# A change to a kernel

A Trainium2 kernel in Tile. Each change is traced through the code before it is run; then its result is given, and at the end why.

## The inputs

From the reference program:

~~~python
D_MODEL = 2048
BATCH = 1
SEQ = 256
DEPTH = 2
N_MIXERS = 4
HEAD_DIM = 128
N_HEADS = D_MODEL // HEAD_DIM
N_KV_HEADS = 4
GROUP = N_HEADS // N_KV_HEADS
INNER = N_HEADS * HEAD_DIM
KV_WIDTH = N_KV_HEADS * HEAD_DIM
IDX_HEADS = 16
IDX_DIM = 64
DSA_TOPK = 256
MOBA_BLOCK = 256
MOBA_TOPK = 3
RET_HEADS = 8
RET_QK_DIM = D_MODEL // RET_HEADS
RET_V_DIM = 2 * RET_QK_DIM
RET_INNER = RET_HEADS * RET_V_DIM
RET_CHUNK = 128
Q_BLOCK = 128
ROPE_THETA = 10000.0
EPS = 1e-6
NEG = -1e30
A_WIDTHS = (INNER, KV_WIDTH, KV_WIDTH, INNER, IDX_HEADS * IDX_DIM, IDX_DIM, IDX_HEADS)
B_WIDTHS = (INNER, KV_WIDTH, KV_WIDTH, INNER)
C_WIDTHS = (RET_HEADS * RET_QK_DIM, RET_HEADS * RET_QK_DIM, RET_INNER, RET_INNER)
D_WIDTHS = (INNER, INNER, INNER, INNER, N_HEADS)
DEPTH_2 = 1
N_MEM = 256
MIX_W = D_MODEL // 2
GLA_HEADS = 4
GLA_DV = MIX_W // GLA_HEADS
GLA_DK = GLA_DV // 2
GLA_RANK = 16
GLA_TAU = 16.0
GLA_CHUNK = 64
SB_HEADS = 8
SB_DH = MIX_W // SB_HEADS
SB_BLOCK = 128
def setup_inputs(seed=0):
    out = dict(first_inputs(seed))
    for name, value in second_inputs(seed + 1).items():
        if name != "x":
            out[name + "_2"] = value
    return out
def setup_inputs(seed=0):
    import zlib
    import numpy as np
    out = dict(_drawn_inputs(seed))
    spreads = {}
    factors = {'a_q_norm': 8.0,
     'a_k_norm': 8.0,
     'b_norm': 8.0,
     'b_q_norm': 8.0,
     'b_k_norm': 8.0,
     'attn_norm_2': 9.866,
     'gla_b_a_2': 4.2,
     'gla_out_norm_2': 64.0,
     'sb_q_norm_2': 200.0,
     'sb_k_norm_2': 200.0,
     'mem_norm_2': 108.352,
     'mem_q_norm_2': 26.526,
     'mem_k_norm_2': 94.482,
     'ffn_norm_2': 32.421}
    for name, (base, spread) in spreads.items():
        noise = np.random.default_rng([zlib.crc32(name.encode()), seed]).standard_normal(out[name].shape)
        drawn = base * np.exp(spread * noise) if base else spread * noise
        out[name] = __import__('jax').numpy.asarray(drawn.astype(out[name].dtype))
    for name, factor in factors.items():
        out[name] = (out[name] * factor).astype(out[name].dtype)
    return out
~~~

## The kernel

This version passes the check below. Parts that the changes do not touch are left out, as marked.

~~~python
from contextlib import ExitStack
import numpy as np
import concourse.bass as bass
import concourse.tile as tile
from concourse import mybir
from concourse._compat import with_exitstack
F32 = mybir.dt.float32
F32R = mybir.dt.float32r
I32 = mybir.dt.int32
AF = mybir.ActivationFunctionType
OP = mybir.AluOpType
AX = mybir.AxisListType
P = 128
T = 256
NT = 2
D = 2048
KG = 2
EPS = 1e-6
NEG = -1e30
C_ID, C_COS, C_SIN, C_COS6, C_SIN6, C_CB = 0, 128, 384, 640, 768, 896
C_A = 1152
C_STRICT, C_NLATER, C_NONES, C_CUM, C_SFX, C_GM, C_IND = 0, 128, 256, 384, 512, 640, 768
C_B = 770
@with_exitstack
def two_blocks_kernel(ctx: ExitStack, tc: tile.TileContext, x_t, x_n, mem_t, mem_n, wa_in, wa_out,
                      wb_in, wb_out, w2_in, w_kv, w_br_gla, w_br_sb, w_br_mem, w_o, w_gu, w_down,
                      gcol, grow, w2b, const_a, const_b, out):
    nc = tc.nc
    cp = ctx.enter_context(tc.tile_pool(name="cp", bufs=1))
    wp = ctx.enter_context(tc.tile_pool(name="wp", bufs=1))
    up = ctx.enter_context(tc.tile_pool(name="up", bufs=1))
    pl = ctx.enter_context(tc.tile_pool(name="pl", bufs=4, space=bass.MemoryType.PSUM))
    pt = ctx.enter_context(tc.tile_pool(name="pt", bufs=2, space=bass.MemoryType.PSUM))
    pa = ctx.enter_context(tc.tile_pool(name="pa", bufs=2, space=bass.MemoryType.PSUM))
    def lin_ps():
        return pl.tile([P, 512], F32, name="lin")
    def tp_ps():
        return pt.tile([P, 512], F32, name="tp")
    def at_ps():
        return pa.tile([P, 512], F32, name="at")
    X = cp.tile([P, NT, D], F32, name="X")
    gc = cp.tile([P, 80], F32, name="gc")
    cid = cp.tile([P, P], F32, name="cid")
    neghalf = cp.tile([P, 16], F32, name="neghalf")
    nc.gpsimd.dma_start(gc, gcol)
    nc.gpsimd.dma_start(cid, const_a[:, C_ID:C_ID + P])
    nc.vector.memset(neghalf, -0.5)
    def unit(i):
        return up.tile([P, 2, 8, T], F32R, name=f"u{i}")
    def sl(t, n=P):
        return slice(t * n, t * n + n)
    def piece(w, k0, c0, n):
        raw = wp.tile([P, KG, 512], F32, name="raw", bufs=5)
        hi = wp.tile([P, KG, 512], F32R, name="hi", bufs=3)
        lo = wp.tile([P, KG, 512], F32R, name="lo", bufs=3)
        nc.sync.dma_start(raw[:, :, :n],
                          w[k0 * P:(k0 + KG) * P, c0:c0 + n].rearrange("(k p) n -> p k n", p=P))
        nc.scalar.copy(hi[:, :, :n], raw[:, :, :n])
        nc.vector.tensor_sub(lo[:, :, :n], raw[:, :, :n], hi[:, :, :n].bitcast(F32))
        return hi, lo
    def linear(units, w, c0, n, k0=0, nk=16, hook=None):
        ps = [lin_ps() for _ in range(NT)]
        for g in range(nk // KG):
            if hook is not None:
                hook(g * KG)
            hi, lo = piece(w, k0 + g * KG, c0, n)
            for j in range(KG):
                kt = g * KG + j
                u, s = units[kt // 8], kt % 8
                for t in range(NT):
                    xh, xl = u[:, 0, s, sl(t)], u[:, 1, s, sl(t)]
                    nc.tensor.matmul(ps[t][:, :n], xh, hi[:, j, :n], start=(kt == 0), stop=False)
                    nc.tensor.matmul(ps[t][:, :n], xh, lo[:, j, :n], start=False, stop=False)
                    nc.tensor.matmul(ps[t][:, :n], xl, hi[:, j, :n], start=False, stop=(kt == nk - 1))
        return ps
    def split(u, s0, n, cols, src):
        hi = u[:, 0, s0:s0 + n, cols]
        nc.scalar.copy(hi, src)
        nc.vector.tensor_sub(u[:, 1, s0:s0 + n, cols], src, hi.bitcast(F32))
    def split_gain(u, s, cols, src, g):
        hi = u[:, 0, s, cols]
        nc.scalar.activation(hi, src, AF.Copy, scale=g)
        nc.vector.scalar_tensor_tensor(u[:, 1, s, cols], src, g, hi.bitcast(F32),
                                       op0=OP.mult, op1=OP.subtract)
    def transposes(src, n=4):
        ps = tp_ps()
        for i in range(n):
            nc.tensor.transpose(ps[:, sl(i)], src[:, sl(i)], cid)
        return ps
    def split_t(units, kt0, t, src):
        ps = transposes(src)
        split(units[kt0 // 8], kt0 % 8, 4, sl(t), ps.rearrange("p (k q) -> p k q", k=4))
    def split_t_gain(units, kt0, t, src, gi):
        ps = transposes(src)
        for i in range(4):
            kt = kt0 + i
            split_gain(units[kt // 8], kt % 8, sl(t), ps[:, sl(i)], gc[:, gi * 16 + kt:gi * 16 + kt + 1])
    def power(pool, dst, src, scale, n, tag):
        v = pool.tile([P, 16], F32, name=f"v_{tag}", tag="pv", bufs=4)
        nc.vector.tensor_scalar(v[:, :n], src, scale, EPS, op0=OP.mult, op1=OP.add)
        nc.gpsimd.tensor_tensor(dst, v[:, :n], neghalf[:, :n], op=OP.pow)
    def square_sum(pool, src, w, dst):
        scr = pool.tile([P, 512], F32, name="scr")
        nc.scalar.activation(scr[:, :w], src, AF.Square, accum_out=dst)
    def layer_rstd(pool, ss, name):
        r = cp.tile([P, NT], F32, name=name)
        m = pool.tile([P, NT], F32, name="m_" + name)
        nc.vector.reduce_sum(out=m, in_=ss, axis=AX.X)
        power(pool, r, m, 1.0 / D, NT, name)
        return r
    def out_proj(pool, units, w, gi, next_units, name, k0=0, nk=16):
        ss = cp.tile([P, NT, 4], F32, name="ss_" + name)
        for c in range(4):
            cs = sl(c, 512)
            ps = linear(units, w, c * 512, 512, nk=nk)
            for t in range(NT):
                nc.vector.tensor_add(X[:, t, cs], ps[t], X[:, t, cs])
                split_t_gain(next_units, 4 * c, t, X[:, t, cs], gi)
                square_sum(pool, X[:, t, cs], 512, ss[:, t, c:c + 1])
        return layer_rstd(pool, ss, "r_" + name)
    def hv(ap, h):
        return ap.rearrange("p (h d) -> p h d", h=h)
    with tc.tile_pool(name="ab", bufs=1) as ab:
        ca = ab.tile([P, C_A - P], F32, name="ca")
        nc.gpsimd.dma_start(ca, const_a[:, P:])
        gr = ab.tile([P, 4, P], F32, name="gr")
        nc.gpsimd.dma_start(gr, grow[:, :512].rearrange("p (g d) -> p g d", g=4))
        def cc(off, n):
            return ca[:, off - P:off - P + n]
# ... lines 130 to 134 left out
        def rope_tables(gi):
            ct = ab.tile([P, NT, P], F32, name=f"ct{gi % 2}", tag=f"ct{gi % 2}")
            st = ab.tile([P, NT, P], F32, name=f"st{gi % 2}", tag=f"st{gi % 2}")
            g = gr[:, gi]
            nc.gpsimd.tensor_tensor(ct, cos, g[:, None, :].to_broadcast([P, NT, P]), op=OP.mult)
            for lo, hi in ((0, 64), (64, 0)):
                nc.gpsimd.tensor_tensor(st[:, :, lo:lo + 64], sin[:, :, lo:lo + 64],
                                        g[:, None, hi:hi + 64].to_broadcast([P, NT, 64]), op=OP.mult)
            return ct, st
        def rope_heads(ps, t, tabs):
            ct, st = tabs
            v = hv(ps, 4)
            ta = ab.tile([P, 4, P], F32, name="ta", bufs=2)
            tb = ab.tile([P, 4, P], F32, name="tb", bufs=2)
            nc.vector.tensor_mul(ta, v, ct[:, t][:, None, :].to_broadcast([P, 4, P]))
            for lo, hi in ((0, 64), (64, 0)):
                nc.vector.tensor_mul(tb[:, :, lo:lo + 64], v[:, :, hi:hi + 64],
                                     st[:, t, lo:lo + 64][:, None, :].to_broadcast([P, 4, 64]))
            nc.vector.tensor_tensor(ta, ta, tb, op=OP.add)
            return ta
        def head_scales(ps, rs, t, mul):
            ss = ab.tile([P, 4], F32, name="hss", bufs=4)
            for h in range(4):
                square_sum(ab, ps[:, sl(h)], P, ss[:, h:h + 1])
            v = ab.tile([P, 4], F32, name="hsv", bufs=4)
            s = ab.tile([P, 4], F32, name="hs", bufs=4)
            nc.vector.tensor_scalar(v, ss, rs[:, t:t + 1], rs[:, t:t + 1], op0=OP.mult, op1=OP.mult)
            power(ab, v, v, 1.0 / P, 4, "hs")
            nc.vector.tensor_scalar(s, v, rs[:, t:t + 1], mul, op0=OP.mult, op1=OP.mult)
            return s
        def k_consume(ps, rs, tabs, kT):
            for t in range(NT):
                s = head_scales(ps[t], rs, t, 1.0)
                rot = rope_heads(ps[t], t, tabs)
                kn = ab.tile([P, 512], F32, name="kn", tag="sg", bufs=2)
                nc.vector.tensor_tensor(hv(kn, 4), rot, s[:, :, None].to_broadcast([P, 4, P]), op=OP.mult)
                tp = transposes(kn)
                nc.scalar.copy(kT[:, :, sl(t)], hv(tp, 4))
        def attention(g, ps, rs, tabs, kT, vS, bias):
            qT = ab.tile([P, 4, T], F32, name="qT", bufs=2)
            og = ab.tile([P, NT, 512], F32, name="og", bufs=2)
            sq = []
            for t in range(NT):
                sq.append(head_scales(ps[t], rs, t, P ** -0.5))
                rot = rope_heads(ps[t], t, tabs)
                tp = transposes(rot.rearrange("p h d -> p (h d)"))
                nc.scalar.copy(qT[:, :, sl(t)], hv(tp, 4))
            for t in range(NT):
                w = P * (t + 1)
                sp = ab.tile([P, 4, T], F32, name="sp", bufs=2)
                mx = ab.tile([P, 4], F32, name="mx", bufs=2)
                nb = ab.tile([P, 4], F32, name="nb", bufs=2)
                sm = ab.tile([P, 4], F32, name="sm", bufs=2)
                ri = ab.tile([P, 4], F32, name="ri", bufs=2)
                per = 512 // w
                for h0 in range(0, 4, per):
                    s_ps = at_ps()
                    for j in range(per):
                        h = h0 + j
                        nc.tensor.matmul(s_ps[:, sl(j, w)], qT[:, h, sl(t)], kT[:, g, :w],
                                         start=True, stop=True)
                    for j in range(per):
                        h = h0 + j
                        nc.vector.tensor_tensor_reduce(sp[:, h, :w], s_ps[:, sl(j, w)], bias[t], 1.0, -3e38,
                                                       OP.add, OP.max, mx[:, h:h + 1])
                nc.vector.scalar_tensor_tensor(nb, mx, -1.0, sq[t], op0=OP.mult, op1=OP.mult)
                for h in range(4):
                    nc.scalar.activation(sp[:, h, :w], sp[:, h, :w], AF.Exp, bias=nb[:, h:h + 1],
                                         scale=sq[t][:, h:h + 1], accum_out=sm[:, h:h + 1])
                nc.vector.reciprocal(ri, sm)
                pT = []
                for b in range(t + 1):
                    tp = tp_ps()
                    for h in range(4):
                        nc.tensor.transpose(tp[:, sl(h)], sp[:, h, sl(b)], cid)
                    pb = ab.tile([P, 4, P], F32, name="pT", bufs=3)
                    nc.scalar.copy(pb, hv(tp, 4))
                    pT.append(pb)
                o_ps = at_ps()
                for h in range(4):
                    for b in range(t + 1):
                        nc.tensor.matmul(o_ps[:, sl(h)], pT[b][:, h], vS[:, b, sl(g)],
                                         start=(b == 0), stop=(b == t))
                nc.vector.tensor_mul(hv(og[:, t], 4), hv(o_ps, 4), ri[:, :, None].to_broadcast([P, 4, P]))
            return og
        def gated(ps, rs, og, units, g):
            for t in range(NT):
                sg = ab.tile([P, 512], F32, name="sg", bufs=2)
                nc.scalar.activation(sg, ps[t], AF.Silu, scale=rs[:, t:t + 1])
                nc.vector.tensor_tensor(sg, sg, og[:, t], op=OP.mult)
                split_t(units, 4 * g, t, sg)
        def k_part(h_units, w_in, rs, tk, hook=None, after=None):
            kT = ab.tile([P, 4, T], F32, name="kT")
            ps = linear(h_units, w_in, 2048, 512, hook=hook)
            if after is not None:
                after()
            k_consume(ps, rs(), tk(), kT)
            return kT
        def v_part(h_units, w_in, rs):
            vS = ab.tile([P, NT, 512], F32, name="vS")
            ps = linear(h_units, w_in, 2560, 512)
            for t in range(NT):
                nc.scalar.activation(vS[:, t], ps[t], AF.Copy, scale=rs[:, t:t + 1])
            return vS
        def groups(h_units, o_units, w_in, rs, tq, kT, vS, bias):
            for g in range(4):
                ps = linear(h_units, w_in, g * 512, 512)
                og = attention(g, ps, rs, tq, kT, vS, bias)
                ps = linear(h_units, w_in, 3072 + g * 512, 512)
                gated(ps, rs, og, o_units, g)
        hA = [unit(0), unit(1)]
        oA = [unit(2), unit(3)]
        def load_x(kt):
            if kt % 4:
                return
            raw = wp.tile([P, 4, T], F32, name="xraw", tag="raw", bufs=5)
            nc.sync.dma_start(raw, x_t[kt * P:(kt + 4) * P, :].rearrange("(k p) t -> p k t", p=P))
            for j in range(4):
                k = kt + j
                split_gain(hA[k // 8], k % 8, slice(0, T), raw[:, j], gc[:, k:k + 1])
        state = {}
        def load_x_rows():
            ssx = ab.tile([P, NT, 4], F32, name="ssx")
            for t in range(NT):
                nc.sync.dma_start(X[:, t], x_n[sl(t)])
                for j in range(4):
                    square_sum(ab, X[:, t, sl(j, 512)], 512, ssx[:, t, j:j + 1])
            state["rA"] = layer_rstd(ab, ssx, "rA")
        kT = k_part(hA, wa_in, lambda: state["rA"], lambda: rope_tables(1), hook=load_x, after=load_x_rows)
        rA = state["rA"]
        with tc.tile_pool(name="ix", bufs=1) as ix:
            kiT = ix.tile([P, T], F32, name="kiT")
            wi = ix.tile([P, NT, 16], F32, name="wi")
            acc = ix.tile([P, NT, T], F32, name="acc")
            def rope_idx(ps, n, t):
                v = hv(ps[:, :n * 64], n)
                ta = ab.tile([P, 6, 64], F32, name="ita", tag="ta", bufs=2)
                tb = ab.tile([P, 6, 64], F32, name="itb", tag="tb", bufs=2)
                r = rA[:, t:t + 1]
                nc.vector.scalar_tensor_tensor(ta[:, :n], v, r, cos6[:, t][:, None, :].to_broadcast([P, n, 64]),
                                               op0=OP.mult, op1=OP.mult)
                for lo, hi in ((0, 32), (32, 0)):
                    nc.vector.scalar_tensor_tensor(
                        tb[:, :n, lo:lo + 32], v[:, :, hi:hi + 32], r,
                        sin6[:, t, lo:lo + 32][:, None, :].to_broadcast([P, n, 32]), op0=OP.mult, op1=OP.mult)
                return ta, tb
            def scores(ps_pair, heads):
                n = len(heads)
                qiT = ix.tile([P, 3, T], F32, name="qiT", bufs=2)
                for t in range(NT):
                    ta, tb = rope_idx(ps_pair[t], n, t)
                    nc.vector.tensor_tensor(ta[:, :n], ta[:, :n], tb[:, :n], op=OP.add)
                    tp = transposes(ta.rearrange("p h d -> p (h d)"), n // 2)
                    nc.scalar.copy(qiT[:, :n // 2, sl(t)], hv(tp[:, :n * 64], n // 2))
                for p in range(n // 2):
                    banks = [at_ps() for _ in range(2)]
                    for t in range(NT):
                        for j in range(2):
                            nc.tensor.matmul(banks[j][:, t * P:t * P + P * (t + 1)], qiT[sl(j, 64), p, sl(t)],
                                             kiT[sl(j, 64), :P * (t + 1)], start=True, stop=True)
                    for j in range(2):
                        h = heads[2 * p + j]
                        rel = ix.tile([P, 384], F32, name="rel", bufs=2)
                        nc.scalar.activation(rel, banks[j][:, :384], AF.Relu)
                        for t in range(NT):
                            w = P * (t + 1)
                            src, wh = rel[:, t * P:t * P + w], wi[:, t, h:h + 1]
                            if h == 12:
                                nc.vector.tensor_scalar(acc[:, t, :w], src, wh, None, op0=OP.mult)
                            else:
                                nc.vector.scalar_tensor_tensor(acc[:, t, :w], src, wh, acc[:, t, :w],
                                                               op0=OP.mult, op1=OP.add)
            ps = linear(hA, wa_in, 5888, 336)
            for t in range(NT):
# ... lines 309 to 311 left out
                kk = ix.tile([P, 2, 64], F32, name="kk", bufs=2)
# ... lines 313 to 321 left out
            def dsa_bias():
                bias = []
                for t in range(NT):
                    w = P * (t + 1)
                    s = acc[:, t, :w]
                    causal = cb[:, T - w:]
                    m8 = ix.tile([P, 8], F32, name="m8", bufs=2)
                    nc.vector.tensor_add(s, s, causal)
                    for _ in range(8):
                        nc.vector.max(out=m8, in_=s)
                        nc.vector.match_replace(out=s, in_to_replace=m8, in_values=s, imm_value=-3e38)
                    b = ab.tile([P, T], F32, name=f"bias{t}")
                    nc.vector.tensor_scalar(b[:, :w], s, -2e38, NEG, op0=OP.is_gt, op1=OP.mult)
                    nc.vector.tensor_add(b[:, :w], b[:, :w], causal)
                    bias.append(b[:, :w])
                return bias
            vS = v_part(hA, wa_in, rA)
            groups(hA, oA, wa_in, rA, rope_tables(0), kT, vS, dsa_bias())
        hB = [unit(0), unit(1)]
        rB = out_proj(ab, oA, wa_out, 1, hB, "B")
        oB = [unit(2), unit(3)]
        kT = k_part(hB, wb_in, lambda: rB, lambda: rope_tables(3))
        vS = v_part(hB, wb_in, rB)
        groups(hB, oB, wb_in, rB, rope_tables(2), kT, vS, [cb[:, P:], cb])
        h2 = [unit(0), unit(1)]
        r2 = out_proj(ab, oB, wb_out, 2, h2, "2")
    ub = ctx.enter_context(tc.tile_pool(name="ub", bufs=1))
    sbT = ub.tile([P, 2, 8, T], F32R, name="u4")
    with tc.tile_pool(name="mx", bufs=1) as mp:
        cB = mp.tile([P, C_B], F32, name="cB")
        nc.gpsimd.dma_start(cB, const_b)
        def k4(shape, name):
            return mp.tile(shape, F32, name=name, tag="k4", bufs=8)
        def k2(shape, name):
            return mp.tile(shape, F32, name=name, tag="k2", bufs=6)
        def k6(shape, name):
            return mp.tile(shape, F32, name=name, tag="k6", bufs=2)
        g2 = k2([P, 512], "g2")
        g3 = k2([P, 256], "g3")
        nc.gpsimd.dma_start(g3, grow[:, 512:768])
        nc.gpsimd.dma_start(g2, grow[:, 768:1280])
        gsb = mp.tile([P, P], F32, name="gsb")
        gmem = mp.tile([P, 256], F32, name="gmem")
        nc.gpsimd.tensor_tensor(gsb, g3[:, 0:128], g3[:, 128:256], op=OP.mult)
        nc.gpsimd.tensor_tensor(gmem, g2[:, 0:256], g2[:, 256:512], op=OP.mult)
        strict = cB[:, C_STRICT:C_STRICT + P]
        nlater = cB[:, C_NLATER:C_NLATER + P]
        nones = cB[:, C_NONES:C_NONES + P]
        cum = cB[:, C_CUM:C_CUM + P]
        sfx = cB[:, C_SFX:C_SFX + P]
        gmask = cB[:, C_GM:C_GM + P].bitcast(I32)
        ind = cB[:, C_IND:C_IND + 2]
        def scales(ps, rs, t, n, w, mul):
            ss = mp.tile([P, 4], F32, name="ss", bufs=4)
            for h in range(n):
                square_sum(mp, ps[:, sl(h, w)], w, ss[:, h:h + 1])
            v = mp.tile([P, 4], F32, name="sv", bufs=4)
            s = mp.tile([P, 4], F32, name="s", bufs=4)
            r = rs[:, t:t + 1]
            nc.vector.tensor_scalar(v[:, :n], ss[:, :n], r, r, op0=OP.mult, op1=OP.mult)
            power(mp, v[:, :n], v[:, :n], 1.0 / w, n, "s")
            nc.vector.tensor_scalar(s[:, :n], v[:, :n], r, mul, op0=OP.mult, op1=OP.mult)
            return s[:, :n]
        def normed(ps, s, n, w, gain=None):
            y = k2([P, 512], "nrm")
            nc.vector.tensor_mul(hv(y, n), hv(ps, n), s[:, :, None].to_broadcast([P, n, w]))
            if gain is not None:
                nc.vector.tensor_tensor(hv(y, n), hv(y, n), gain[:, None, :].to_broadcast([P, n, w]), op=OP.mult)
            return y
        def to_t(dst, t, src):
            tp = transposes(src)
            nc.scalar.copy(dst[:, :, sl(t)], hv(tp, 4))
        def scaled(dst, ps, rs):
            for t in range(NT):
                nc.scalar.activation(dst[:, t], ps[t], AF.Copy, scale=rs[:, t:t + 1])
        for half in range(2):
            kT = k4([P, 4, T], "skT")
            qT = k4([P, 4, T], "sqT")
            vS = k4([P, NT, 512], "svS")
            ps = linear(h2, w2_in, 4112 + half * 512, 512)
            for t in range(NT):
                s = scales(ps[t], r2, t, 4, P, 1.0)
                to_t(kT, t, normed(ps[t], s, 4, P, gsb))
            ps = linear(h2, w2_in, 5136 + half * 512, 512)
            scaled(vS, ps, r2)
            ps = linear(h2, w2_in, 3088 + half * 512, 512)
            for t in range(NT):
                s = scales(ps[t], r2, t, 4, P, P ** -0.5)
                to_t(qT, t, normed(ps[t], s, 4, P))
            Z = k6([P, 4, 3, P], "Z")
            E = k6([P, 4, 3, P], "E")
            fl = lambda ap: ap.rearrange("p b q -> p (b q)")
            for h in range(4):
                z = at_ps()
                nc.tensor.matmul(z[:, 0:256], kT[:, h, 0:128], qT[:, h, :], start=True, stop=True)
                nc.tensor.matmul(z[:, 256:384], kT[:, h, 128:256], qT[:, h, 128:256], start=True, stop=True)
                nc.scalar.activation(fl(E[:, h]), z[:, :384], AF.Abs)
                nc.vector.tensor_copy(fl(Z[:, h]), z[:, :384])
            Ef, Zf = (a.rearrange("p h b q -> p (h b q)") for a in (E, Z))
            nc.scalar.activation(Ef, Ef, AF.Exp, scale=-1.0)
            nc.scalar.activation(Ef, Ef, AF.Ln, bias=1.0)
            m2 = strict[:, None, :].to_broadcast([P, 2, P])
            for h in range(4):
                s = fl(E[:, h])
# ... lines 426 to 428 left out
                r = at_ps()
                nc.tensor.matmul(r[:, 0:256], nlater, s[:, 0:256], start=True, stop=False)
                nc.tensor.matmul(r[:, 128:256], nones, s[:, 256:384], start=False, stop=True)
                nc.tensor.matmul(r[:, 256:384], nlater, s[:, 256:384], start=True, stop=True)
                nc.vector.tensor_add(fl(Z[:, h]), r[:, :384], fl(Z[:, h]))
            for h in range(4):
# ... lines 435 to 437 left out
                o = at_ps()
                nc.tensor.matmul(o[:, 0:256], vS[:, 0, sl(h)], af[:, 0:256], start=True, stop=False)
                nc.tensor.matmul(o[:, 128:256], vS[:, 1, sl(h)], af[:, 256:384], start=False, stop=True)
                split(sbT, half * 4 + h, 1, slice(0, T), o[:, 0:256][:, None, :])
        memI = [unit(2), unit(3)]
        def load_mem(kt):
            if kt % 4:
                return
            raw = wp.tile([P, 4, T], F32, name="mraw", tag="raw", bufs=5)
            nc.sync.dma_start(raw, mem_t[kt * P:(kt + 4) * P, :].rearrange("(k p) t -> p k t", p=P))
            for j in range(4):
                k = kt + j
                split_gain(memI[k // 8], k % 8, slice(0, T), raw[:, j], gc[:, 48 + k:49 + k])
        ssm = mp.tile([P, NT, 2], F32, name="ssm")
        for t in range(NT):
            for j in range(2):
                raw = wp.tile([P, 1024], F32, name="nraw", tag="raw", bufs=5)
                nc.sync.dma_start(raw, mem_n[sl(t), sl(j, 1024)])
                nc.scalar.activation(raw, raw, AF.Square, accum_out=ssm[:, t, j:j + 1])
        rM = layer_rstd(mp, ssm, "rM")
        mkT = [k4([P, 4, T], "mkT") for _ in range(2)]
        mvS = [k4([P, NT, 512], "mvS") for _ in range(2)]
        for half in range(2):
            ps = linear(memI, w_kv, half * 512, 512, hook=load_mem if half == 0 else None)
            for t in range(NT):
                s = scales(ps[t], rM, t, 2, 256, 1.0)
                to_t(mkT[half], t, normed(ps[t], s, 2, 256, gmem))
        for half in range(2):
            ps = linear(memI, w_kv, 1024 + half * 512, 512)
            scaled(mvS[half], ps, rM)
        memT = unit(2)
        for half in range(2):
            ps = linear(h2, w2_in, 6160 + half * 512, 512)
            qT = k4([P, 4, T], "sqT")
            pT = k4([P, 4, T], "mpT")
            for t in range(NT):
                s = scales(ps[t], r2, t, 2, 256, 256 ** -0.5)
                y = k2([P, 512], "nrm")
                nc.scalar.copy(y, ps[t])
                to_t(qT, t, y)
                sc = at_ps()
                for h in range(2):
# ... lines 480 to 482 left out
                mx = mp.tile([P, 2], F32, name="mmx", bufs=2)
                nb = mp.tile([P, 2], F32, name="mnb", bufs=2)
                sm = mp.tile([P, 2], F32, name="msm", bufs=2)
                ri = mp.tile([P, 2], F32, name="mri", bufs=2)
# ... lines 487 to 497 left out
            for h in range(2):
                o = at_ps()
                for k in range(2):
                    vc = slice(h * 256 + k * P, h * 256 + k * P + P)
                    for m in range(2):
                        nc.tensor.matmul(o[:, sl(k, 256)], mvS[half][:, m, vc], pT[:, 2 * h + m, :],
                                         start=(m == 0), stop=(m == 1))
                split(memT, (half * 2 + h) * 2, 2, slice(0, T), hv(o, 2))
        glaT = unit(3)
        gaT = k2([17, T], "gaT")
        nc.vector.memset(gaT, 1.0)
        w2s = k2([17, 512], "w2s")
        nc.gpsimd.dma_start(w2s, w2b)
        def silu_gate(ps, c0, n):
            ggla = k2([P, 512], "ggla")
            nc.gpsimd.dma_start(ggla[:, :n], grow[:, 1280 + c0 % 256:1280 + c0 % 256 + n])
            sg = []
            for t in range(NT):
                s = k2([P, 384], "sgr")
                nc.scalar.activation(s[:, :n], ps[t][:, :n], AF.Silu, scale=r2[:, t:t + 1])
                nc.vector.tensor_mul(s[:, :n], s[:, :n], ggla[:, :n])
                sg.append(s)
            return sg
        ps = linear(h2, w2_in, 2816, 272)
        sg3 = silu_gate(ps, 768, 256)
        dec = mp.tile([P, 4, 4], F32, name="dec")
        eb = k6([P, NT, 512], "eb")
        enb = k6([P, NT, 512], "enb")
        kd = k4([P, NT, 512], "kd")
        ls = k4([P, NT, 512], "ls")
        for t in range(NT):
            ga = mp.tile([P, 16], F32, name="ga", bufs=2)
            nc.vector.tensor_scalar(ga, ps[t][:, 256:272], r2[:, t:t + 1], None, op0=OP.mult)
            tp = tp_ps()
            nc.tensor.transpose(tp[:16, :P], ga, cid)
            nc.vector.tensor_copy(gaT[:16, sl(t)], tp[:16, :P])
        ups = []
# ... lines 535 to 539 left out
        nc.scalar.activation(ls, ls, AF.Exp, scale=-1.0)
# ... lines 541 to 555 left out
        r2q = mp.tile([P, NT], F32, name="r2q")
        nc.vector.tensor_scalar(r2q, r2, P ** -0.5, None, op0=OP.mult)
        keT = k4([P, 4, T], "skT")
        ps = linear(h2, w2_in, 512, 512)
# ... lines 560 to 565 left out
        for half in range(2):
# ... lines 567 to 570 left out
            for n in range(3):
                t, rows = n // 2, sl(n % 2, 64)
                u_ps = at_ps()
                for j in range(2):
                    h = half * 2 + j
                    nc.tensor.matmul(u_ps[:, sl(j, 256)], kd[rows, t, sl(h)], v[rows, t, sl(j, 256)],
                                     start=True, stop=True)
                for j in range(2):
                    h = half * 2 + j
                    if n == 0:
                        nc.vector.tensor_copy(S[0][:, h], u_ps[:, sl(j, 256)])
                    else:
                        nc.vector.scalar_tensor_tensor(S[n][:, h], S[n - 1][:, h], dec[:, h, n:n + 1],
                                                       u_ps[:, sl(j, 256)], op0=OP.mult, op1=OP.add)
        ps = linear(h2, w2_in, 0, 512)
        qeT = k4([P, 4, T], "sqT")
        sT = k6([P, 4, NT, P], "sT")
        nc.gpsimd.memset(sT, 0.0)
        for t in range(NT):
            nc.vector.scalar_tensor_tensor(eb[:, t], ps[t], r2q[:, t:t + 1], eb[:, t], op0=OP.mult, op1=OP.mult)
            to_t(qeT, t, eb[:, t])
        on = [k4([P, NT, 512], "on") for _ in range(2)]
        for h in range(4):
            s_ps = at_ps()
            for t in range(NT):
                nc.tensor.matmul(s_ps[:, sl(t)], keT[:, h, sl(t)], qeT[:, h, sl(t)], start=True, stop=True)
            for t in range(NT):
                nc.vector.copy_predicated(sT[:, h, t], gmask, s_ps[:, sl(t)])
        for h in range(4):
            vh = sl(h % 2, 256)
            for t in range(NT):
                o = at_ps()
                o = o[:, :256]
                for n in range(2):
                    r = sl(n, 64)
                    c = 2 * t + n
                    nc.tensor.matmul(o[r], sT[:, h, t, r], gv[h // 2][:, t, vh], start=True, stop=(c == 0))
                    if c:
                        nc.tensor.matmul(o[r], qeT[:, h, sl(c, 64)], S[c - 1][:, h], start=False, stop=True)
                ss = mp.tile([P, 1], F32, name="oss", bufs=4)
                ro = mp.tile([P, 1], F32, name="oro", bufs=4)
                square_sum(mp, o, 256, ss)
                power(mp, ro, ss, 1.0 / 256, 1, "o")
                nc.vector.tensor_scalar(on[h // 2][:, t, vh], o, ro, None, op0=OP.mult)
        def gla_out(c0, n, sg):
            for t in range(NT):
                for k in range(n // P):
                    c = c0 + k * P
                    nc.vector.tensor_mul(on[c // 512][:, t, c % 512:c % 512 + P],
                                         on[c // 512][:, t, c % 512:c % 512 + P], sg[t][:, sl(k)])
                tp = tp_ps()
                for k in range(n // P):
                    c = c0 + k * P
                    nc.tensor.transpose(tp[:, sl(k)], on[c // 512][:, t, c % 512:c % 512 + P], cid)
                split(glaT, c0 // P, n // P, sl(t), hv(tp[:, :n], n // P))
        gla_out(768, 256, sg3)
        for c0 in (0, 384):
            ps = linear(h2, w2_in, 2048 + c0, 384)
            gla_out(c0, 384, silu_gate(ps, c0, 384))
    with tc.tile_pool(name="mg", bufs=1) as mg:
        mer = [mg.tile([P, 2, 8, T], F32R, name=f"mer{i}") for i in range(2)]
        for c in range(4):
            m = [mg.tile([P, 512], F32, name=f"m{t}", bufs=2) for t in range(NT)]
            for i, (u, w, b) in enumerate(((memT, w_br_mem, 2), (sbT, w_br_sb, 1), (glaT, w_br_gla, 0))):
                ps = linear(h2, w2_in, 7184 + b * D + c * 512, 512)
                sg = []
                for t in range(NT):
                    g = mg.tile([P, 512], F32, name="mgs", bufs=4)
# ... lines 639 to 651 left out
        DFF = 5632
        NCH = DFF // 512
        def gate_up(c, u, s0):
            ps = linear(hF, w_gu, c * 512, 512)
            sg = []
            for t in range(NT):
                g = mg.tile([P, 512], F32, name="mgs", bufs=4)
                nc.scalar.activation(g, ps[t], AF.Silu, scale=rF[:, t:t + 1])
                sg.append(g)
            ps = linear(hF, w_gu, DFF + c * 512, 512)
            for t in range(NT):
                nc.vector.scalar_tensor_tensor(sg[t], ps[t], rF[:, t:t + 1], sg[t], op0=OP.mult, op1=OP.mult)
                split_t([u], s0, t, sg[t])
        def down(u, c0, nch, last):
            for c in range(4):
                cs = sl(c, 512)
                ps = linear([u], w_down, c * 512, 512, k0=c0 * 4, nk=4 * nch)
                for t in range(NT):
                    nc.vector.tensor_add(X[:, t, cs], ps[t], X[:, t, cs])
                    if last:
                        nc.sync.dma_start(out[sl(t), cs], X[:, t, cs])
        groups = [(c, min(2, NCH - c)) for c in range(0, NCH, 2)]
        pend = None
        for i, (c0, n) in enumerate(groups):
            u = ub.tile([P, 2, 8, T], F32R, name="u4") if i % 3 == 0 else unit(1 + i % 3)
# ... lines 677 to 682 left out
def _constants():
    pos = np.arange(T, dtype=np.float32)[:, None]
    cos, sin = [], []
    for d in (128, 64):
        e = -np.arange(0, d, 2, dtype=np.float32) / np.float32(d)
        ang = (pos * (10000.0 ** e.astype(np.float64)).astype(np.float32)).astype(np.float64)
        c, s = np.cos(ang).astype(np.float32), np.sin(ang).astype(np.float32)
        cos.append(np.concatenate([c, c], 1))
        sin.append(np.concatenate([-s, s], 1))
    i = np.arange(P)
    fold = lambda a: a.reshape(NT, P, -1).transpose(1, 0, 2).reshape(P, -1)
    causal = np.where(i[None, :] <= i[:, None], 0.0, NEG)
    ca = np.concatenate([np.eye(P), fold(cos[0]), fold(sin[0]), fold(cos[1]), fold(sin[1]),
                         np.zeros((P, P)), causal], 1).astype(np.float32)
    r, c = i[:, None], i[None, :]
    same = (r // 64) == (c // 64)
    cb = np.concatenate([
        (r < c) * 1.0,
        (r > c) * -1.0,
        -np.ones((P, P)),
        (same & (r <= c)) / 16.0,
        (same & (r > c)) / 16.0,
        (same & (r <= c)) * 1.0,
        (r // 64 == np.arange(2)[None, :]) / 16.0,
    ], 1).astype(np.float32)
    return ca, cb
def _layout(inputs):
    f = lambda n: np.asarray(inputs[n])
    gains = np.stack([f("a_norm")[0], f("b_norm")[0], f("attn_norm_2")[0], f("mem_norm_2")[0],
                      f("ffn_norm_2")[0]])
# ... lines 713 to 718 left out
    arrays = {
        "x_t": x.T, "x_n": x, "mem_t": mem.T, "mem_n": mem,
        "wa_in": f("a_w_in")[0], "wa_out": f("a_w_out")[0],
        "wb_in": f("b_w_in")[0], "wb_out": f("b_w_out")[0],
# ... lines 723 to 730 left out
def kernel(**inputs):
    import concourse.bacc as _bacc
    from concourse.bass_utils import run_bass_kernel_spmd as _run
    arrays = _layout(inputs)
    nc = _bacc.Bacc("TRN2", target_bir_lowering=False, num_devices=1)
    args = {n: nc.dram_tensor(n, a.shape, mybir.dt.from_np(a.dtype), kind="ExternalInput").ap()
            for n, a in arrays.items()}
    args["out"] = nc.dram_tensor("out_0_dram", (T, D), F32, kind="ExternalOutput").ap()
    with tile.TileContext(nc, schedule_with_timeline_sim=True) as tc:
        two_blocks_kernel(tc, **args)
    r = _run(nc, [arrays], core_ids=[0])
    return np.asarray(r.results[0]["out_0_dram"]).reshape(1, T, D)
~~~

## The check

Each version is built for the chip and then run in the instruction-level simulator with its race detector on. The run must end, and the outputs must be finite and agree with the reference within bounds. A version can fail by a data race, a semaphore race, a deadlock, NaN or inf, wrong values, a read of memory that it has not written, or a refusal by the build. The simulator fills memory that was never written with NaN and refuses most reads of bytes that still belong to an earlier tile. Tile gives a tile its slot at its first write; tiles of one tag take their slots in the order in which the code first writes them, while other ready work may be reordered; a deadlock over slots is found when the kernel is built. The race detector takes semaphore waits and drains, with what follows from them, as order. Queue order serves between TensorE's matmuls and transposes, except in the row-tile case below; on another engine it does not order a compute instruction's write after an earlier compute instruction's read, whatever the distance. It also counts as data races, when nothing orders them, two engines on one PSUM bank and 32-partition quadrant, reads included; two matmuls from different row tiles of one tiling mode into one bank and quadrant; and two Pool instructions in which different Q7 cores both read or both write the same 16 partitions, the cores being counted from each operand's start partition. A wait on an engine's compute instruction covers its earlier compute instructions. Most reads of SBUF or PSUM bytes last written under another tensor's name are refused, padding included.

## Change 1, to the kernel above

~~~diff
--- before.py
+++ after.py
@@ -14,13 +14,14 @@
 T = 256
 NT = 2
 D = 2048
+KL = 4
 KG = 2
 EPS = 1e-6
 NEG = -1e30
 C_ID, C_COS, C_SIN, C_COS6, C_SIN6, C_CB = 0, 128, 384, 640, 768, 896
 C_A = 1152
-C_STRICT, C_NLATER, C_NONES, C_CUM, C_SFX, C_GM, C_IND = 0, 128, 256, 384, 512, 640, 768
-C_B = 770
+C_STRICT, C_NLATER, C_NONES, C_CUM, C_SFX, C_IND = 0, 128, 256, 384, 512, 640
+C_B = 642
 @with_exitstack
 def two_blocks_kernel(ctx: ExitStack, tc: tile.TileContext, x_t, x_n, mem_t, mem_n, wa_in, wa_out,
                       wb_in, wb_out, w2_in, w_kv, w_br_gla, w_br_sb, w_br_mem, w_o, w_gu, w_down,
@@ -49,29 +50,34 @@
         return up.tile([P, 2, 8, T], F32R, name=f"u{i}")
     def sl(t, n=P):
         return slice(t * n, t * n + n)
-    def piece(w, k0, c0, n):
-        raw = wp.tile([P, KG, 512], F32, name="raw", bufs=5)
-        hi = wp.tile([P, KG, 512], F32R, name="hi", bufs=3)
-        lo = wp.tile([P, KG, 512], F32R, name="lo", bufs=3)
-        nc.sync.dma_start(raw[:, :, :n],
-                          w[k0 * P:(k0 + KG) * P, c0:c0 + n].rearrange("(k p) n -> p k n", p=P))
-        nc.scalar.copy(hi[:, :, :n], raw[:, :, :n])
-        nc.vector.tensor_sub(lo[:, :, :n], raw[:, :, :n], hi[:, :, :n].bitcast(F32))
-        return hi, lo
-    def linear(units, w, c0, n, k0=0, nk=16, hook=None):
+    def piece(w, k0, nk, c0, n):
+        raw = wp.tile([P, KL, 512], F32, name="raw", bufs=3)
+        nc.sync.dma_start(raw[:, :nk, :n],
+                          w[k0 * P:(k0 + nk) * P, c0:c0 + n].rearrange("(k p) n -> p k n", p=P))
+        for j in range(0, nk, KG):
+            m = min(KG, nk - j)
+            hi = wp.tile([P, KG, 512], F32R, name="hi", bufs=4)
+            lo = wp.tile([P, KG, 512], F32R, name="lo", bufs=4)
+            src = raw[:, j:j + m, :n]
+            nc.scalar.copy(hi[:, :m, :n], src)
+            nc.vector.tensor_sub(lo[:, :m, :n], src, hi[:, :m, :n].bitcast(F32))
+            for i in range(m):
+                yield k0 + j + i, hi[:, i, :n], lo[:, i, :n]
+    def linear(units, w, c0, n, k0=0, nk=16, pieces=None, hook=None):
         ps = [lin_ps() for _ in range(NT)]
-        for g in range(nk // KG):
+        k = k0
+        for m in pieces or [KL] * (nk // KL):
             if hook is not None:
-                hook(g * KG)
-            hi, lo = piece(w, k0 + g * KG, c0, n)
-            for j in range(KG):
-                kt = g * KG + j
+                hook(k, m)
+            for kk, hi, lo in piece(w, k, m, c0, n):
+                kt = kk - k0
                 u, s = units[kt // 8], kt % 8
                 for t in range(NT):
                     xh, xl = u[:, 0, s, sl(t)], u[:, 1, s, sl(t)]
-                    nc.tensor.matmul(ps[t][:, :n], xh, hi[:, j, :n], start=(kt == 0), stop=False)
-                    nc.tensor.matmul(ps[t][:, :n], xh, lo[:, j, :n], start=False, stop=False)
-                    nc.tensor.matmul(ps[t][:, :n], xl, hi[:, j, :n], start=False, stop=(kt == nk - 1))
+                    nc.tensor.matmul(ps[t][:, :n], xh, hi, start=(kt == 0), stop=False)
+                    nc.tensor.matmul(ps[t][:, :n], xh, lo, start=False, stop=False)
+                    nc.tensor.matmul(ps[t][:, :n], xl, hi, start=False, stop=(kt == nk - 1))
+            k += m
         return ps
     def split(u, s0, n, cols, src):
         hi = u[:, 0, s0:s0 + n, cols]
@@ -100,7 +106,7 @@
         nc.vector.tensor_scalar(v[:, :n], src, scale, EPS, op0=OP.mult, op1=OP.add)
         nc.gpsimd.tensor_tensor(dst, v[:, :n], neghalf[:, :n], op=OP.pow)
     def square_sum(pool, src, w, dst):
-        scr = pool.tile([P, 512], F32, name="scr")
+        scr = pool.tile([P, 256 if pool.name == "mx" else 512], F32, name="scr")
         nc.scalar.activation(scr[:, :w], src, AF.Square, accum_out=dst)
     def layer_rstd(pool, ss, name):
         r = cp.tile([P, NT], F32, name=name)
@@ -171,8 +177,8 @@
                 tp = transposes(kn)
                 nc.scalar.copy(kT[:, :, sl(t)], hv(tp, 4))
         def attention(g, ps, rs, tabs, kT, vS, bias):
-            qT = ab.tile([P, 4, T], F32, name="qT", bufs=2)
-            og = ab.tile([P, NT, 512], F32, name="og", bufs=2)
+            qT = ab.tile([P, 4, T], F32, name="qT")
+            og = ab.tile([P, NT, 512], F32, name="og")
             sq = []
             for t in range(NT):
                 sq.append(head_scales(ps[t], rs, t, P ** -0.5))
@@ -223,9 +229,9 @@
                 nc.scalar.activation(sg, ps[t], AF.Silu, scale=rs[:, t:t + 1])
                 nc.vector.tensor_tensor(sg, sg, og[:, t], op=OP.mult)
                 split_t(units, 4 * g, t, sg)
-        def k_part(h_units, w_in, rs, tk, hook=None, after=None):
+        def k_part(h_units, w_in, rs, tk, pieces=None, hook=None, after=None):
             kT = ab.tile([P, 4, T], F32, name="kT")
-            ps = linear(h_units, w_in, 2048, 512, hook=hook)
+            ps = linear(h_units, w_in, 2048, 512, pieces=pieces, hook=hook)
             if after is not None:
                 after()
             k_consume(ps, rs(), tk(), kT)
@@ -243,24 +249,22 @@
                 ps = linear(h_units, w_in, 3072 + g * 512, 512)
                 gated(ps, rs, og, o_units, g)
         hA = [unit(0), unit(1)]
-        oA = [unit(2), unit(3)]
-        def load_x(kt):
-            if kt % 4:
-                return
-            raw = wp.tile([P, 4, T], F32, name="xraw", tag="raw", bufs=5)
-            nc.sync.dma_start(raw, x_t[kt * P:(kt + 4) * P, :].rearrange("(k p) t -> p k t", p=P))
-            for j in range(4):
-                k = kt + j
-                split_gain(hA[k // 8], k % 8, slice(0, T), raw[:, j], gc[:, k:k + 1])
+        xr = up.tile([P, 16, T], F32, name="xr", tag="u2")
+        first = [1, 1, 2, 4, 4, 4]
+        def load_x(k0, m):
+            nc.sync.dma_start(xr[:, k0:k0 + m], x_t[k0 * P:(k0 + m) * P, :].rearrange("(k p) t -> p k t", p=P))
+            for k in range(k0, k0 + m):
+                split_gain(hA[k // 8], k % 8, slice(0, T), xr[:, k], gc[:, k:k + 1])
         state = {}
         def load_x_rows():
             ssx = ab.tile([P, NT, 4], F32, name="ssx")
             for t in range(NT):
-                nc.sync.dma_start(X[:, t], x_n[sl(t)])
+                tc.keep_in_program_order(nc.sync.dma_start(X[:, t], x_n[sl(t)]))
                 for j in range(4):
                     square_sum(ab, X[:, t, sl(j, 512)], 512, ssx[:, t, j:j + 1])
             state["rA"] = layer_rstd(ab, ssx, "rA")
-        kT = k_part(hA, wa_in, lambda: state["rA"], lambda: rope_tables(1), hook=load_x, after=load_x_rows)
+        kT = k_part(hA, wa_in, lambda: state["rA"], lambda: rope_tables(1), pieces=first,
+                    hook=load_x, after=load_x_rows)
         rA = state["rA"]
         with tc.tile_pool(name="ix", bufs=1) as ix:
             kiT = ix.tile([P, T], F32, name="kiT")
@@ -280,7 +284,7 @@
                 return ta, tb
             def scores(ps_pair, heads):
                 n = len(heads)
-                qiT = ix.tile([P, 3, T], F32, name="qiT", bufs=2)
+                qiT = ix.tile([P, 3, T], F32, name="qiT")
                 for t in range(NT):
                     ta, tb = rope_idx(ps_pair[t], n, t)
                     nc.vector.tensor_tensor(ta[:, :n], ta[:, :n], tb[:, :n], op=OP.add)
@@ -336,6 +340,7 @@
                     bias.append(b[:, :w])
                 return bias
             vS = v_part(hA, wa_in, rA)
+            oA = [unit(2), unit(3)]
             groups(hA, oA, wa_in, rA, rope_tables(0), kT, vS, dsa_bias())
         hB = [unit(0), unit(1)]
         rB = out_proj(ab, oA, wa_out, 1, hB, "B")
@@ -351,9 +356,9 @@
         cB = mp.tile([P, C_B], F32, name="cB")
         nc.gpsimd.dma_start(cB, const_b)
         def k4(shape, name):
-            return mp.tile(shape, F32, name=name, tag="k4", bufs=8)
+            return mp.tile(shape, F32, name=name, tag="k4", bufs=7)
         def k2(shape, name):
-            return mp.tile(shape, F32, name=name, tag="k2", bufs=6)
+            return mp.tile(shape, F32, name=name, tag="k2", bufs=4)
         def k6(shape, name):
             return mp.tile(shape, F32, name=name, tag="k6", bufs=2)
         g2 = k2([P, 512], "g2")
@@ -369,7 +374,7 @@
         nones = cB[:, C_NONES:C_NONES + P]
         cum = cB[:, C_CUM:C_CUM + P]
         sfx = cB[:, C_SFX:C_SFX + P]
-        gmask = cB[:, C_GM:C_GM + P].bitcast(I32)
+        gmask = cum.bitcast(I32)
         ind = cB[:, C_IND:C_IND + 2]
         def scales(ps, rs, t, n, w, mul):
             ss = mp.tile([P, 4], F32, name="ss", bufs=4)
@@ -394,6 +399,17 @@
         def scaled(dst, ps, rs):
             for t in range(NT):
                 nc.scalar.activation(dst[:, t], ps[t], AF.Copy, scale=rs[:, t:t + 1])
+        memI = [unit(2), unit(3)]
+        def load_mem(k0):
+            raw = wp.tile([P, 8, T], F32, name="mraw", tag="raw", bufs=3)
+            nc.sync.dma_start(raw, mem_t[k0 * P:(k0 + 8) * P, :].rearrange("(k p) t -> p k t", p=P))
+            for k in range(k0, k0 + 8):
+                split_gain(memI[k // 8], k % 8, slice(0, T), raw[:, k - k0], gc[:, 48 + k:49 + k])
+        ssm = mp.tile([P, NT, 1], F32, name="ssm")
+        def load_mem_rows(t):
+            raw = wp.tile([P, D], F32, name="nraw", tag="raw", bufs=3)
+            nc.sync.dma_start(raw, mem_n[sl(t)])
+            nc.scalar.activation(raw, raw, AF.Square, accum_out=ssm[:, t])
         for half in range(2):
             kT = k4([P, 4, T], "skT")
             qT = k4([P, 4, T], "sqT")
@@ -402,8 +418,10 @@
             for t in range(NT):
                 s = scales(ps[t], r2, t, 4, P, 1.0)
                 to_t(kT, t, normed(ps[t], s, 4, P, gsb))
+            load_mem(8 * half)
             ps = linear(h2, w2_in, 5136 + half * 512, 512)
             scaled(vS, ps, r2)
+            load_mem_rows(half)
             ps = linear(h2, w2_in, 3088 + half * 512, 512)
             for t in range(NT):
                 s = scales(ps[t], r2, t, 4, P, P ** -0.5)
@@ -439,26 +457,11 @@
                 nc.tensor.matmul(o[:, 0:256], vS[:, 0, sl(h)], af[:, 0:256], start=True, stop=False)
                 nc.tensor.matmul(o[:, 128:256], vS[:, 1, sl(h)], af[:, 256:384], start=False, stop=True)
                 split(sbT, half * 4 + h, 1, slice(0, T), o[:, 0:256][:, None, :])
-        memI = [unit(2), unit(3)]
-        def load_mem(kt):
-            if kt % 4:
-                return
-            raw = wp.tile([P, 4, T], F32, name="mraw", tag="raw", bufs=5)
-            nc.sync.dma_start(raw, mem_t[kt * P:(kt + 4) * P, :].rearrange("(k p) t -> p k t", p=P))
-            for j in range(4):
-                k = kt + j
-                split_gain(memI[k // 8], k % 8, slice(0, T), raw[:, j], gc[:, 48 + k:49 + k])
-        ssm = mp.tile([P, NT, 2], F32, name="ssm")
-        for t in range(NT):
-            for j in range(2):
-                raw = wp.tile([P, 1024], F32, name="nraw", tag="raw", bufs=5)
-                nc.sync.dma_start(raw, mem_n[sl(t), sl(j, 1024)])
-                nc.scalar.activation(raw, raw, AF.Square, accum_out=ssm[:, t, j:j + 1])
         rM = layer_rstd(mp, ssm, "rM")
         mkT = [k4([P, 4, T], "mkT") for _ in range(2)]
         mvS = [k4([P, NT, 512], "mvS") for _ in range(2)]
         for half in range(2):
-            ps = linear(memI, w_kv, half * 512, 512, hook=load_mem if half == 0 else None)
+            ps = linear(memI, w_kv, half * 512, 512)
             for t in range(NT):
                 s = scales(ps[t], rM, t, 2, 256, 1.0)
                 to_t(mkT[half], t, normed(ps[t], s, 2, 256, gmem))
@@ -511,12 +514,14 @@
         def silu_gate(ps, c0, n):
             ggla = k2([P, 512], "ggla")
             nc.gpsimd.dma_start(ggla[:, :n], grow[:, 1280 + c0 % 256:1280 + c0 % 256 + n])
-            sg = []
-            for t in range(NT):
-                s = k2([P, 384], "sgr")
-                nc.scalar.activation(s[:, :n], ps[t][:, :n], AF.Silu, scale=r2[:, t:t + 1])
-                nc.vector.tensor_mul(s[:, :n], s[:, :n], ggla[:, :n])
-                sg.append(s)
+            if n <= 256:
+                both = k2([P, NT, 256], "sgr")
+                sg = [both[:, t, :n] for t in range(NT)]
+            else:
+                sg = [k2([P, 512], "sgr")[:, :n] for t in range(NT)]
+            for t in range(NT):
+                nc.scalar.activation(sg[t], ps[t][:, :n], AF.Silu, scale=r2[:, t:t + 1])
+                nc.vector.tensor_mul(sg[t], sg[t], ggla[:, :n])
             return sg
         ps = linear(h2, w2_in, 2816, 272)
         sg3 = silu_gate(ps, 768, 256)
@@ -589,7 +594,7 @@
         for t in range(NT):
             nc.vector.scalar_tensor_tensor(eb[:, t], ps[t], r2q[:, t:t + 1], eb[:, t], op0=OP.mult, op1=OP.mult)
             to_t(qeT, t, eb[:, t])
-        on = [k4([P, NT, 512], "on") for _ in range(2)]
+        on = [k6([P, NT, 512], "on0"), k4([P, NT, 512], "on1")]
         for h in range(4):
             s_ps = at_ps()
             for t in range(NT):
@@ -702,7 +707,6 @@
         -np.ones((P, P)),
         (same & (r <= c)) / 16.0,
         (same & (r > c)) / 16.0,
-        (same & (r <= c)) * 1.0,
         (r // 64 == np.arange(2)[None, :]) / 16.0,
     ], 1).astype(np.float32)
     return ca, cb
~~~

### Trace

**Step 1. Inventory, in diff order.**
- Constants: `KL = 4` is added, `C_GM` is dropped, `C_IND` becomes 640 and `C_B` becomes 642.
- `piece` and `linear`: tag `raw` is [P,4,512] with 3 slots; `hi` and `lo` have 4 slots each; `piece` becomes a generator; `pieces` and a two-argument hook appear.
- `square_sum`: `scr` is 256 wide in pool `mx`.
- `attention`: `qT` and `og` have one slot.
- `k_part`: passes `pieces` on.
- x load: `xr` under tag `u2`; `oA` is created later; the X row DMAs are wrapped in `keep_in_program_order`.
- `qiT` has one slot.
- `k4` goes to 7 slots and `k2` to 4.
- `gmask = cum.bitcast(I32)`.
- The memory loads move into the stick-breaking loop; `ssm` is [P,NT,1].
- `silu_gate`: one `both` tile when n <= 256.
- `on[0]` moves to tag `k6`.
- `_constants`: the 1.0 mask is removed.

**Step 2. Constant offsets.** Printed order is now strict 0, nlater 128, nones 256, cum 384, sfx 512, ind 640..641. Width is 5·128+2 = 642 = `C_B`, so the whole-array DMA into `cB` matches.

**Step 3. Does 1/16 serve as a mask?** `copy_predicated(sT[:, h, t], gmask, ...)` reads int32 bits. The old 1.0 was 0x3f800000; 1/16 is 0x3d800000, also nonzero. The condition `same & (r <= c)` is the same in both blocks, and zeros stay zero bits.

**Step 4. `piece` by hand.** With `first = [1,1,2,4,4,4]` (sum 16):
- Trip one has k=0, m=1. The inner loop gives j=0, m=min(2,1)=1; row 0 of `hi` and `lo` is written and `(0, hi[:,0], lo[:,0])` is yielded, with start=True.
- A middle trip has k=4, m=4: j=0 yields 4 and 5, j=2 yields 6 and 7.
- The last has k=12 and yields 12..15, with stop at kt=15.

Only written rows are read. For `down`, nk is 8 or 4 with k0=c0*4; `kt = kk - k0` starts at 0 and `units[kt // 8]` stays 0. `k` and `kk` agree with the weight rows. The caller's `m` is not disturbed by the generator's local `m`.

**Step 5. Can `raw`, `hi`, `lo` deadlock?** Each `raw` frees after its copies and subtractions. Each `hi`/`lo` pair frees after the matmuls of its two rows, which precede the next pair in code order. `mraw` and `nraw` are 8·256·4 = 2048·4 = 8192 bytes, the size of `raw`. `mraw` waits on `memI`, whose slots come from `oB`, last read by an earlier `out_proj`. No cycle.

**Step 6. `xr` on `u2`.** Its size is 16·256·4 = 16384, equal to a unit. The default tag is the name: `kn` with `tag="sg"` already relies on that beside `name="sg"`. `load_x` writes `xr[:, k0:k0+m]` and then reads exactly those rows. `oA[0]` is first written in `gated`, after all of these reads in code order; Tile adds the wait. The matmuls reading hA do not need u2.

**Step 7. `keep_in_program_order`.** This builder call is not defined in the printed code and the Trainium skill does not say what it does. The wrapped DMAs write `X`, which has its own slot, so pinning them behind earlier weight loads on the sync queue forms no loop.

**Step 8. Single-slot `qT`, `og`, `qiT`.** `groups` runs attention(g), linear, gated(g), then attention(g+1). `og` of g has its last read in gated(g), before the next write in code. `qT` is read by score matmuls of the same call, and `qiT` likewise within `scores`. All are serial.

**Step 9. Moved memory loads.** Half 0 loads rows k 0..7 into `memI[0]`; half 1 loads 8..15 into `memI[1]`. Before `linear(memI, ...)` all 16 are written. `load_mem_rows(0)` and `(1)` write both columns of `ssm`; `accum_out=ssm[:, t]` is [P,1], and `reduce_sum` over X takes [P,2,1] to [P,2]. `memT = unit(2)` is first written after the w_kv linears.

**Step 10. `k4` with 7 slots.** The memory stage holds two `mkT`, two `mvS`, `sqT`, `mpT`: 6; the second `sqT` can be a seventh. In GLA, the allocation lines of `gv` and `S` are left out; taking both as `k4` (their 4096-byte shapes fit), the half loop holds kd, keT, gv0, gv1, S0, S1, S2 = 7, with `ls` already finished. `qeT` needs one more: kd's last read is the u_ps matmul of half 1, before it and independent of it. `on1` is first written at h=2, when keT (all `s_ps` matmuls) and gv0 are done. It closes with nothing spare in the half loop.

**Step 11. `k6`.** eb and enb occupy both slots. `sT` takes enb's after keT is built (left-out lines read it). `on0` takes eb's after `to_t(qeT, t, eb[:, t])`, which precedes it. No slot is needed by a predecessor of its own release.

**Step 12. `k2` with 4 slots.** gaT, w2s, ggla, `both` make exactly 4; the old two-tile form would have made 5. ggla then frees, and gaT and w2s free after the decay matmuls. Later calls hold ggla plus two `sgr` = 3, after `gla_out(768, 256, sg3)` released `both`. `sg[t][:, sl(k)]` stays inside n: k reaches 1 for 256 and 2 for 384.

**Step 13. `scr` at 256.** Users in `mx` pass w = 128 or 256. `pool.name` must equal "mx"; the pool is created with that name.

**Step 14. Space in `mx`, bytes per partition, 32-byte granules.**
- Outer pools: cp = 16384+320+512+64+256 small = 17536; wp = 24576+16384+16384 = 57344; up 65536; ub 16384. Sum 156800.
- mx: cB 2592, k4 28672, k2 8192, k6 12288, gsb and gmem 1536, scales 384, scr 1024, pv 256, ssm and m_rM 64, softmax smalls 256, dec 64, ga 128, r2q 32, oss/oro 256. Sum 55744.

The total is 212544 against 208 KiB = 212992, which the Trainium skill gives as about what is usable. Left: a few hundred bytes. A separate tile in left-out lines could exceed that and cannot be excluded.

**Step 15. Other phases.** ab is 58368; with 17536+57344+65536 it makes 198784. ix adds 1024+128+2048+3072+3072+1024+64 = 10432, total 209216, 3776 left before tiles in left-out lines. mg: 156800+32768+8192+8192+2048+256+32 = 208288, 4704 left, with lines 639-651 unseen.

**Step 16. Races and PSUM.** No PSUM pool, bank use or row-tile pattern changes. The new `both` tile is written by ScalarE and then in place by VectorE, under Tile's own dependencies. New operands are SBUF with ScalarE, VectorE and DMA, all legal.

**Step 17. Weighing.** No printed line yields a fault. The riskiest new reuse is `on[0]` on `k6` with `k4` at 7, closed by `to_t(qeT, t, eb[:, t])` and the `s_ps` matmuls preceding the first `on` writes. The remaining risk is space: a few hundred bytes in `mx`, and the left-out lines. The forecast is a pass, with a build refusal as the alternative.

Verdict before the run: it passes the check (chance of passing: 83 in 100).

### Result

The version passed the check.

## Why change 1 passed

A near version deadlocked:

~~~text
DeadlockException: Deadlock detected!
Tile sgr_8909 (needed by I-8910, InstActivation from kernel.py::520) is waiting for a slot of tag 'k2' of pool 'mx' (bufs=4); all of that tag's slots are held by gaT_8762, ggla_8904, sgr_8906, w2s_8764.
Tile lin_9124 (needed by I-9134, InstMatmult from kernel.py::77) is waiting for a slot of tag 'lin' (without tag= or offset=, a tile's tag is its name) of pool 'pl' (bufs=4); all of that tag's slots are held by lin_8767, lin_8966, lin_8967, lin_9123.
[cut]
~~~

From that version to this one:

~~~diff
--- before.py
+++ after.py
@@ -515,10 +515,12 @@
             ggla = k2([P, 512], "ggla")
             nc.gpsimd.dma_start(ggla[:, :n], grow[:, 1280 + c0 % 256:1280 + c0 % 256 + n])
-            sg = []
-            for t in range(NT):
-                s = k2([P, 384], "sgr")
-                nc.scalar.activation(s[:, :n], ps[t][:, :n], AF.Silu, scale=r2[:, t:t + 1])
-                nc.vector.tensor_mul(s[:, :n], s[:, :n], ggla[:, :n])
-                sg.append(s)
+            if n <= 256:
+                both = k2([P, NT, 256], "sgr")
+                sg = [both[:, t, :n] for t in range(NT)]
+            else:
+                sg = [k2([P, 512], "sgr")[:, :n] for t in range(NT)]
+            for t in range(NT):
+                nc.scalar.activation(sg[t], ps[t][:, :n], AF.Silu, scale=r2[:, t:t + 1])
+                nc.vector.tensor_mul(sg[t], sg[t], ggla[:, :n])
             return sg
         ps = linear(h2, w2_in, 2816, 272)
~~~

The tightest place is tag `k2`, cut to `bufs=4`. When `silu_gate(ps, 768, 256)` runs, `gaT` (its `memset` precedes) and `w2s` (its DMA precedes) are live, and their later uses come after the call. `ggla` makes three, so one slot is left. `both = k2([P, NT, 256], "sgr")` serves both row tiles from that slot: 2·256·4 = 2048 bytes, the size of [P,512].

The near version called `k2([P, 384], "sgr")` once per `t`. Its message shows that form failing: `sgr_8909` waits for a slot while `gaT_8762, ggla_8904, sgr_8906, w2s_8764` hold all four. `ggla` cannot go before the second `tensor_mul`, which needs the missing tile; the first `sgr` is kept for `gla_out(768, 256, sg3)`. The message also shows `lin_8767` held, likely `ps[1]`, still unread by the second Silu. That would stall later `lin` users, but the exact path that keeps `gaT` and `w2s` is not printed.

The n = 384 calls still take two `sgr` tiles, but follow `gla_out(768, 256, sg3)`; with `ggla` they need three. In the passing kernel before the change, `bufs=6` covered the five tiles.

The deciding rule, from the stated slot behaviour and the message: when all slots of its tag are held, a tile's first write waits until one is released, and if every such release needs the waiting write first, the build deadlocks.

On a chip. No chip run of this version is shown, and a pass in the simulator leaves that open.

The trace in hindsight. The forecast was right. Step 12 decided it: "gaT, w2s, ggla, `both` make exactly 4; the old two-tile form would have made 5", which is the set of holders in the message plus the waiting tile. The byte sums recount: 55744 in `mx` and 212544 with the outer pools, just below about 208 KiB. The result settles the doubts over space, over `keep_in_program_order` in step 7, and over slots for this build. Step 10 guessed that `gv` and `S` use `k4`, and step 11 relied on left-out reads of `enb`; step 12's release of `gaT` and `w2s` also lies in left-out lines.

To carry over. When a change lowers the slot count of a shared tag, list at each first write every tile of that tag that still has a later use, helper tiles returned to the caller included, and compare the count with `bufs`.
